# A change to a kernel

A Trainium2 kernel in raw Bass. Each change is traced through the code before it is run; then its result is given, and at the end why.

## The inputs

From the reference program:

~~~python
D_MODEL = 1024
BATCH = 1
SEQ = 256
DEPTH = 1
DEC_BATCH = 8
DEC_SEQ = 16
PAST_LEN = 256
CHUNK = 64
D_MIX = D_MODEL
GDN_HEADS = 4
GDN_HEAD_DIM = 128
GDN_WIDTH = GDN_HEADS * GDN_HEAD_DIM
QKV_CONV_WIDTH = 4
CONF_WIDTH = D_MIX - GDN_WIDTH
DW_CONV_WIDTH = 31
N_EXPERTS = 32
TOP_K = 4
D_EXPERT = 1024
SWIGLU_LIMIT = 7.0
SWIGLU_ALPHA = 1.702
MOE_BLOCK = 128
RMS_EPS = 1e-6
LN_EPS = 1e-5
L2_EPS = 1e-6
QKV_COLS = 3 * GDN_WIDTH
Z_COLS = GDN_WIDTH
BETA_COLS = GDN_HEADS
DECAY_COLS = GDN_HEADS
GLU_COLS = 2 * CONF_WIDTH
D_IN_PROJ = QKV_COLS + Z_COLS + BETA_COLS + DECAY_COLS + GLU_COLS
SPLITS = (QKV_COLS, QKV_COLS + Z_COLS, QKV_COLS + Z_COLS + BETA_COLS,
          QKV_COLS + Z_COLS + BETA_COLS + DECAY_COLS)
kernel_name = "hymba_gdn_conformer_moe_stream_step"
_drawn_inputs = setup_inputs
def setup_inputs(seed: int = 0) -> dict:
    key = jax.random.key(seed)
    ks = jax.random.split(key, 32)
    f32 = jnp.float32
    nrm = lambda k, shape, s: jax.random.normal(k, shape, f32) * s
    dt = jnp.exp(jax.random.uniform(ks[10], (DEPTH, GDN_HEADS), f32, np.log(1e-3), np.log(1e-1)))
    return {
        "x_prompt": nrm(ks[0], (BATCH, SEQ, D_MODEL), 1.0),
        "x_sample": nrm(ks[1], (DEC_BATCH, DEC_SEQ, D_MODEL), 1.0),
        "state_gdn": nrm(ks[2], (DEPTH, DEC_BATCH, GDN_HEADS, GDN_HEAD_DIM, GDN_HEAD_DIM), 0.1),
        "state_qkv_conv": nrm(ks[3], (DEPTH, DEC_BATCH, QKV_CONV_WIDTH - 1, QKV_COLS), 1.0),
        "state_dwconv": nrm(ks[4], (DEPTH, DEC_BATCH, DW_CONV_WIDTH - 1, CONF_WIDTH), 0.5),
        "norm_mix_g": 1.0 + nrm(ks[5], (DEPTH, D_MODEL), 0.02),
        "w_in": nrm(ks[6], (DEPTH, D_MODEL, D_IN_PROJ), D_MODEL ** -0.5),
        "w_conv_qkv": nrm(ks[7], (DEPTH, QKV_CONV_WIDTH, QKV_COLS), QKV_CONV_WIDTH ** -0.5),
        "a_log": jnp.log(jax.random.uniform(ks[8], (DEPTH, GDN_HEADS), f32, 1.0, 16.0)),
        "dt_bias": dt + jnp.log(-jnp.expm1(-dt)),
        "w_onorm": 1.0 + nrm(ks[9], (DEPTH, GDN_HEAD_DIM), 0.02),
        "b_glu": nrm(ks[11], (DEPTH, GLU_COLS), 0.02),
        "w_dw": nrm(ks[12], (DEPTH, DW_CONV_WIDTH, CONF_WIDTH), DW_CONV_WIDTH ** -0.5),
        "b_dw": nrm(ks[13], (DEPTH, CONF_WIDTH), 0.02),
        "ln_g": 1.0 + nrm(ks[14], (DEPTH, CONF_WIDTH), 0.02),
        "ln_b": nrm(ks[15], (DEPTH, CONF_WIDTH), 0.02),
        "w_out": nrm(ks[16], (DEPTH, D_MIX, D_MODEL), D_MIX ** -0.5),
        "norm_ffn_g": 1.0 + nrm(ks[17], (DEPTH, D_MODEL), 0.02),
        "w_router": nrm(ks[18], (DEPTH, D_MODEL, N_EXPERTS), D_MODEL ** -0.5),
        "b_router": nrm(ks[19], (DEPTH, N_EXPERTS), 0.01),
        "w_gate_up": nrm(ks[20], (DEPTH, N_EXPERTS, D_MODEL, 2 * D_EXPERT), D_MODEL ** -0.5),
        "b_gate_up": nrm(ks[21], (DEPTH, N_EXPERTS, 2 * D_EXPERT), 0.01),
        "w_down": nrm(ks[22], (DEPTH, N_EXPERTS, D_EXPERT, D_MODEL), D_EXPERT ** -0.5),
        "b_down": nrm(ks[23], (DEPTH, N_EXPERTS, D_MODEL), 0.01),
        "norm_final_g": 1.0 + nrm(ks[24], (D_MODEL,), 0.02),
    }
def setup_inputs(seed=0):
    import zlib
    import numpy as np
    out = dict(_drawn_inputs(seed))
    spreads = {}
    factors = {'b_gate_up': 8.0, 'b_down': 8.0, 'norm_final_g': 2.842}
    for name, (base, spread) in spreads.items():
        noise = np.random.default_rng([zlib.crc32(name.encode()), seed]).standard_normal(out[name].shape)
        drawn = base * np.exp(spread * noise) if base else spread * noise
        out[name] = __import__('jax').numpy.asarray(drawn.astype(out[name].dtype))
    for name, factor in factors.items():
        out[name] = (out[name] * factor).astype(out[name].dtype)
    return out
~~~

## The kernel

This version passes the check below. Parts that the changes do not touch are left out, as marked.

~~~python
from contextlib import ExitStack
import numpy as np
import concourse.bass as bass
from concourse import mybir
F32 = mybir.dt.float32
BF16 = mybir.dt.bfloat16
I32 = mybir.dt.int32
U32 = mybir.dt.uint32
ALU = mybir.AluOpType
ACT = mybir.ActivationFunctionType
AX_X = mybir.AxisListType.X
P = 128
D = 1024
KD = D // P
NT = 3
# ... lines 16 to 44 left out
LEVELS = 7
S_LEVELS = 4
# ... lines 47 to 54 left out
MATS = ["ones", "ident", "strict", "incl_p", "incl_s", "later_p", "later_s"] + [f"level{l}" for l in range(LEVELS)]
# ... lines 56 to 72 left out
def stream_step(nc, xT, x_prompt, x_sample, state_gdn, hist_q, hist_u, params, consts, w_in, w_out, g_ffn,
                g_final, w_router, w_gate_up, b_gate_up, w_down, b_down,
                y_out, sp_out, ss_out, q_state_out, u_state_out):
    with ExitStack() as ctx:
# ... lines 77 to 162 left out
        g_s, l_s, sg_b, t_s, a_s, actT, actT_wide = (wscratch(512) for _ in range(7))
# ... lines 164 to 240 left out
        s_st = sem("conv_states_staged")
        s_ln, s_xc, s_lsq, s_ln2, s_lroot, s_lnd, s_conf = (sem(x) for x in (
            "ln_sum", "ln_centred", "ln_squared", "ln_sum2", "ln_root", "ln_scaled", "conformer_ready"))
        s_a1, s_gBc, s_dif, s_dT, s_a1d = (sem(x) for x in ("gram_ready", "decay_rows", "decay_diff", "decay_exp", "gram_taken"))
        s_lt, s_e1, s_tr, s_d1 = sem("level_rows"), sem("inverse_start"), sem("inverse_T"), sem("inverse_T_taken")
        s_x, s_xs, s_pq, s_de = sem("level_x"), sem("level_x_taken"), sem("level_pq"), sem("level_done")
        s_vk, s_vke = sem("vk_turned"), sem("vk_taken")
        s_wt, s_wte, s_v, s_ve = sem("w_ready"), sem("w_taken"), sem("vnew_ready"), sem("vnew_taken")
        s_qg, s_t1, s_t1e = sem("q_decayed"), sem("stream_terms"), sem("stream_terms_taken")
        s_o, s_osq, s_ort, s_on = sem("o_ready"), sem("o_squared"), sem("o_root"), sem("o_normed")
        s_ot, s_oTd = sem("o_turned"), sem("oT_ready")
        s_s, s_sd, s_km = sem("state_ready"), sem("state_taken"), sem("k_masked")
        s_mix, s_x2, s_x2q, s_x2r, s_h2 = (sem(x) for x in (
            "mix_ready", "x2_ready", "x2_squared", "x2_root", "h2_ready"))
        s_h2t, s_h2te = sem("h2_turned"), sem("h2T_ready")
        s_lg, s_gx, s_ge = sem("logits_ready"), sem("gate_max"), sem("gate_exp")
        s_m, s_pp, s_hp, s_hp0 = sem("mask_ready"), sem("places_ready"), sem("row_hits_ready"), sem("first_hits_ready")
        s_tabs = sem("tables_ready")
        s_w = [sem(f"w_landed{i}") for i in range(NPART)]
        s_wu, s_whalf = sem("w_used"), sem("w_landed_last_half")
        s_xg4, s_xg5, s_xt4, s_xt5 = (sem(x) for x in ("rows_gathered_low", "rows_gathered_high", "rowsT_low", "rowsT_high"))
        s_up, s_lo = sem("high_and_middle_parts"), sem("rests_and_low_parts")
        H_PARTS = 2 * NT
        s_gnow, s_gcol, s_gcs = sem("unit_gates_ready"), sem("slot_gates_ready"), sem("slot_gates_taken")
        s_gt, s_gtc, s_cmb, s_add = sem("hits_turned"), sem("hitsT_ready"), sem("rows_combined"), sem("rows_added")
        s_sel, s_g, s_sig, s_act = (sem(x) for x in ("sel_ready", "gate_clamped", "sig_ready", "act_ready"))
        s_att, s_atr, s_yc = sem("act_turned"), sem("actT_ready"), sem("y_copied")
        s_gall, s_allT, s_allTe, s_bd = (sem(x) for x in ("gates_final", "gates_all_turned", "gates_all_taken", "b_down_in"))
        x_dve, x_act, x_pe = sem("extra_vector_steps"), sem("extra_scalar_steps"), sem("extra_tensor_steps")
        s_acc = sem("y_ready")
        s_fin = sem("final_squared")
        s_frt = sem("final_root")
        s_stq = sem("states_out")
        s_yout = sem("y_out_stored")
        s_qsq = sem("qk_squared")
        s_cn, s_edk, s_bsplit = sem("lengths_squared"), sem("edges_scaled"), sem("bias_split")
        s_masks, s_causal = sem("masks_rounded"), sem("attention_masked")
        s_bpart, s_brest = sem("bias_parts"), sem("bias_rests")
        s_lin = sem("linear_ready")
        s_dve, s_pool = sem("vector_order"), sem("pool_order")
        s_dec, s_sev, s_smp_done = sem("states_decayed"), sem("state_gain_taken"), sem("sample_states_done")
        s_ones = sem("ones_set")
        s_sout, s_ssout = sem("prompt_state_out"), sem("sample_state_out")
        JOB_BANK = [0, 1, 2, 3, 6, 7, 0, 1, 2, 3, 6, 7, 0, 1, 2, 3, 0, 1, 2, 3, 0, 1, 6, 7]
        DW_STEPS = []
        for i_ in range(0, 12 + DW * CC):
            DW_STEPS += [(c, i_ - AHEAD * c) for c in range(CC) if 0 <= i_ - AHEAD * c < DW]
        NORM_BANK = (4, 6, 7)
        GRAM_BANK = (4, 0, 4)
        N_STAGED = CC + 1
        def taken(j):
# ... lines 292 to 304 stand in the diff
        STATE_BANK = (1, 3, 4, 1, 3, 1, 3, 5)
        FIRST_STATES = 5
        COMBINE_BANK = (2, 3, 4, 5, 0, 1)
        WIDE_COMBINE = (2, 3, 0, 1, 2, 3)
        WIDE_BANK = 3
        V_PLACE, V_ROWS, V_GATES, V_SEL, V_XT, V_CLAMP, V_LIN, V_T, V_ACT, V_ACTT, V_ADD = 1, 2, 3, 4, 5, 6, 7, 8, 9, 10, 16
        A_XT, A_GATEST, A_SIG, A_Y = 1, 2, 3, 5
        T_ROWS, T_GATES, T_ACT, T_COMBINE = 1, 2, 3, 9
        USED = [r + 1 for r in range(GU - 1)] + [GU + 3, GU + 4, GU + 6]
        USES, GATE_UP_DONE, DOWN_DONE = GU + 6, GU + 3, GU + 6
        def x_at(i, each, step):
            return i * each + step
        def halves(x, l, which):
            return x.rearrange("p (g two s) -> p g two s", two=2, s=1 << l)[:, :, which]
        smp4 = s_smp.rearrange("p (b h v) -> p b h v", b=NB, h=H)
        k_only = [flat(vb_, 0), flat(vb_, 1), flat(vb_, 2), flat(kd_, 0), flat(kd_, 1), flat(kbe_, 0), flat(kbe_, 1),
                  flat(kd_, 2)]
        added = [qkvc[:, NT * D + 512 * i:NT * D + 512 * (i + 1)] for i in range(3)]
        block = ctx.enter_context(nc.Block())
        @block.sync
        def _(sp):
            half = KD * T // 2
            sp.dma_start(hT[:, 0:half], xT[:, 0:half]).then_inc(s_xT, 16)
            sp.dma_start(hT[:, half:], xT[:, half:]).then_inc(s_xT2, 16)
            for j in range(4):
                sp.dma_start(wjob[0][:, j], w_in[:, j * KD * P:(j + 1) * KD * P].rearrange("p (k n) -> p k n", k=KD))\
                  .then_inc(s_job0[j], 16)
            def load_win(i):
                sp.dma_start(wbuf[i % 3], w_in[:, i * KD * 512:(i + 1) * KD * 512]).then_inc(s_win[i % 3], 16)
            load_win(1)
            load_win(2)
            sp.dma_start(mats[:, P:len(MATS) * P], consts[:, P:len(MATS) * P]).then_inc(s_cst, 16)
            sp.dma_start(cst[:], consts[:, len(MATS) * P:]).then_inc(s_cst, 16)
            sp.dma_start(s_smp.rearrange("p (b v) -> p b v", v=P), state_gdn.rearrange("b h k v -> k (b h) v"))\
              .then_inc(s_state, 16)
            for n in TILES:
                src = x_prompt[n * P:(n + 1) * P, :] if n < 2 else x_sample
                sp.dma_start(xt3[:, n, :], src).then_inc(s_xt, 16)
            sp.dma_start(gff[:, :], g_ffn.partition_broadcast(P)).then_inc(s_gff, 16)
            for i in range(3, NCHUNK):
                sp.wait_ge(s_proj, 4 * (i - 2))
                load_win(i)
            for a in range(2):
                sp.wait_ge(s_proj, 4 * (NCHUNK - 2 + a))
                sp.dma_start(wbuf[a], w_out[:, a * KD * 512:(a + 1) * KD * 512]).then_inc(s_win[a], 16)
            sp.wait_ge(s_proj, NJ)
            for j in range(3):
                sp.dma_start(braw[NE * j:NE * (j + 1), :], b_gate_up).then_inc(s_bias, 16)
            sp.wait_ge(s_conf, CC)
            sp.wait_ge(s_sout, 16)
# ... lines 355 to 386 left out
            sp.wait_ge(s_tabs, 2)
            n_extra = sp.value_load(tab[0:1, NX:NX + 1], min_val=0, max_val=NX)
            with sp.Fori(0, NX_OUTER) as g:
                with sp.If(g * NX_INNER < n_extra):
                    with sp.Fori(0, NX_INNER) as i0:
                        i = g * NX_INNER + i0
                        with sp.If(i < n_extra):
                            ei = sp.value_load(tab[0:1, bass.ds(i, 1)], min_val=0, max_val=NE - 1)
                            load_expert(sp, ei, lambda s: i * USES + ((NE - 4) * USES + USED[s]))
            for e in (NE - 3, NE - 2):
                number = sp.value_load(expert_no[0:1, e:e + 1], min_val=0, max_val=NE - 1)
                load_expert(sp, number, lambda s: n_extra * USES + ((e - 1) * USES + USED[s]))
            number = sp.value_load(expert_no[0:1, NE - 1:NE], min_val=0, max_val=NE - 1)
            for r in range(NPART):
                sp.wait_ge(s_wu, n_extra * USES + ((NE - 2) * USES + USED[r]))
                load_piece(sp, number, r, 0, GQ if r < GU else DQ // 2 if r == NPART - 1 else DQ)
            load_piece(sp, number, NPART - 1, DQ // 2, DQ, s_whalf)
            for n in TILES:
                sp.wait_ge(s_acc, n + 1)
                sp.dma_start(y_out[n * P:(n + 1) * P, :], xt3[:, n, :]).then_inc(s_yout, 16)
            sp.wait_ge(s_yout, 16 * NT)
        @block.gpsimd
        def _(pool):
            order = Count(s_pool)
            def link(ins):
                pool.wait_ge(s_pool, order.inc(ins))
            pool.memset(mat("ones"), 1.0).then_inc(s_ones, 1)
            pool.memset(epst[:, 0:1], RMS_EPS).then_inc(s_eps, 1)
            pool.memset(epst[:, 1:2], LN_EPS).then_inc(s_eps, 1)
            pool.memset(epst[:, 2:3], L2_EPS).then_inc(s_eps, 1)
            pool.memset(ux3[:, :, 0, 0:DW - 1], 0.0).then_inc(s_ext, 1)
            pool.memset(ux3[:, :, 1, 0:DW - 1 - TS], 0.0).then_inc(s_ext, 1)
            pool.memset(qx3[:, :, 0, 0:QW - 1], 0.0).then_inc(s_ext, 1)
            pool.wait_ge(s_hist, 32)
            for c in range(CC):
                pool.tensor_copy(ux3[:, c, NBP:, 0:DW - 1], hu[:, c]).then_inc(s_ext, 1)
            for c in range(QC):
                pool.tensor_copy(qx3[:, c, NBP:, 0:QW - 1], hq[:, c]).then_inc(s_ext, 1)
            ust4 = ust[:].rearrange("p (c b j) -> p c b j", c=CC, b=9)
            qst4 = qst[:].rearrange("p (c b j) -> p c b j", c=QC, b=9)
            for c in range(CC):
                pool.wait_ge(s_uh, 2 * (c + 1))
                pool.tensor_copy(ust4[:, c], ux3[:, c, NBP - 1:, TS:]).then_inc(s_st, 1)
            pool.wait_ge(s_evac, taken(JZ - 1))
            pool.tensor_copy(qst4, qx3[:, :, NBP - 1:, TS:]).then_inc(s_st, 1)
            pool.wait_ge(s_st, N_STAGED)
            pool.dma_start(q_state_out, qst[:]).then_inc(s_stq, 16)
            pool.dma_start(u_state_out, ust[:]).then_inc(s_stq, 16)
            pool.wait_ge(s_cst, 32)
            for n in TILES:
# ... lines 437 to 444 stand in the diff
                    else:
                        pool.wait_ge(s_x, LT_AT[l - 1, n])
                    pool.tensor_tensor(tile4(lt_, n), tile4(mt_, n), mat4(f"level{l}"), ALU.mult).then_inc(s_lt, 1)
            pool.wait_ge(s_bias, 48)
            pool.wait_ge(s_lt, N_STEPS)
            pool.wait_ge(s_e1, NT)
            pool.wait_ge(s_a1, NT)
            link(pool.tensor_copy(bparts[0:3 * NE], braw[0:3 * NE, :]))
            pool.tensor_tensor(braw[0:3 * NE, :], braw[0:3 * NE, :], bparts[0:3 * NE], ALU.subtract).then_inc(s_brest, 1)
            pool.wait_ge(s_brest, 1)
            pool.wait_ge(s_sd, 2)
            pool.dma_start(sp_out.rearrange("h k v -> k h v"), s_prm.rearrange("p (h v) -> p h v", h=H)).then_inc(s_sout, 16)
            pool.wait_ge(s_t1, 1)
            for b in range(NB):
                pool.tensor_tensor(smp4[:, b], smp4[:, b],
                                   tile4(eg_, 2)[:, :, TS * b + TS - 1:TS * b + TS].to_broadcast([P, H, P]),
                                   ALU.mult).then_inc(s_dec, 1)
            pool.wait_ge(s_v, NT)
            for b in range(NB):
                pool.tensor_scalar(k_only[b], flat(kd_, 2), cst[:, X_BLK + b:X_BLK + b + 1], None,
                                   ALU.mult).then_inc(s_km, 1)
            pool.wait_ge(s_dec, NB)
            for b in range(NB):
                pool.wait_ge(s_sev, b + 1)
                pool.tensor_tensor(smp4[:, b], smp4[:, b], added[b % 3].rearrange("p (h v) -> p h v", h=H),
                                   ALU.add).then_inc(s_smp_done, 1)
            pool.wait_ge(s_smp_done, NB)
            pool.dma_start(ss_out.rearrange("b h k v -> k (b h) v"),
                           s_smp.rearrange("p (b v) -> p b v", v=P)).then_inc(s_ssout, 16)
            pool.wait_ge(s_bpart, 2)
            pool.tensor_tensor(braw[2 * NE:3 * NE, :], braw[2 * NE:3 * NE, :], bparts[2 * NE:3 * NE], ALU.subtract)\
                .then_inc(s_brest, 1)
        @block.scalar
        def _(act):
            act.dma_start(par[:], params).then_inc(s_par, 16)
            act.dma_start(cb[:, 0:CC * NB * 30], hist_u).then_inc(s_hist, 16)
            act.dma_start(cb[:, CC * NB * 30:CC * NB * 30 + QC * NB * 3], hist_q).then_inc(s_hist, 16)
            for k in range(KD):
                act.wait_ge(s_xT if k < KD // 2 else s_xT2, 16)
                act.activation(sq3[:, k], hT3[:, k], ACT.Square).then_inc(s_sq, 1)
            act.wait_ge(s_eps, 3)
            act.wait_ge(s_ssum, 1)
            act.activation(rB, bank[4][:, 0:T], ACT.Sqrt, bias=epst[:, 0:1], scale=1.0 / D).then_inc(s_rt, 1)
            act.wait_ge(s_par, 16)
            def first_sigmoid(c):
                act.wait_ge(s_evd, 2 * c + 2)
                act.activation(oT3[:, c], oT3[:, c], ACT.Sigmoid, bias=col("b_glu", CC + c)).then_inc(s_evac, 1)
            def pasts(c):
                act.wait_ge(s_u, c + 1)
                act.activation(ux3[:, c, 1:NBP, DW - 1 - TS:DW - 1], ux3[:, c, 0:NBP - 1, DW - 1:], ACT.Copy).then_inc(s_uh, 1)
                act.activation(ux3[:, c, 2:NBP, 0:DW - 1 - TS], ux3[:, c, 0:NBP - 2, UE - (DW - 1 - TS):], ACT.Copy)\
                   .then_inc(s_uh, 1)
            def evac(j):
# ... lines 498 to 502 left out
                elif kind == "gb":
                    act.activation(oT3[:, c], ps, ACT.Sigmoid, bias=col("b_glu", CC + c)).then_inc(s_evac, 1)
                elif kind == "z":
# ... lines 506 to 517 left out
            def lengths(g, to):
                for n in TILES:
# ... lines 520 to 536 left out
            evac(5)
            evac(6)
            pasts(2)
            evac(7)
            pasts(3)
            act.wait_ge(s_bag, 3)
            act.activation(beta, bl_, ACT.Sigmoid).then_inc(s_bae, 1)
            act.activation(e1_, ab_, ACT.Exp, scale=-1.0).then_inc(s_bae, 1)
            act.activation(ea[:, 0:H], col("a_log", 0, H), ACT.Exp).then_inc(s_bae, 1)
            act.wait_ge(s_bag, 4)
            act.activation(l1_, e1_, ACT.Ln).then_inc(s_bae, 1)
            evac(8)
            evac(9)
            evac(10)
            silu(0)
            silu(1)
            act.wait_ge(s_cs, 1)
            act.activation(ec, bank[5][:, 32:44], ACT.Exp).then_inc(s_cse, 1)
            act.activation(ed, bank[5][:, 64:76], ACT.Exp).then_inc(s_cse, 1)
            act.activation(gc, bank[5][:, 32:44], ACT.Copy).then_inc(s_cse, 1)
            evac(11)
            evac(12)
            silu(2)
            silu(3)
            evac(13)
            lengths(0, lt_)
            evac(14)
            silu(4)
            silu(5)
            length_roots(0, rk)
            evac(15)
            evac(16)
            silu(6)
            silu(7)
            evac(17)
            lengths(1, mt_)
            evac(18)
            length_roots(1, rq)
            evac(19)
            silu(8)
            silu(9)
            decay_exps(0)
            evac(20)
            evac(21)
            silu(10)
            silu(11)
            decay_exps(1)
            evac(22)
            evac(23)
            decay_exps(2)
            def copy_heads(dst, src, cols, n):
# ... lines 588 to 605 stand in the diff
                        act.wait_ge(s_edk, 1)
                        act.wait_ge(s_st, N_STAGED)
# ... lines 608 to 614 stand in the diff
                       .then_inc(s_lroot, 1)
            for c in range(CC):
                act.wait_ge(s_lnd, c + 1)
                act.activation(cb3[:, c], cb3[:, c], ACT.Silu, bias=col("ln_b", c), scale=col("ln_g", c))\
                   .then_inc(s_conf, 1)
            def v_new(n):
                act.wait_ge(s_v, n + 1)
                act.activation(flat(kbe_, n), bank[1], ACT.Copy).then_inc(s_ve, 1)
            def out_root(n):
                act.wait_ge(s_o, n + 1)
                for h in range(H):
                    act.activation(tile4(at_, n)[:, h], bank[2][:, h * P:(h + 1) * P], ACT.Square,
                                   scale=rq[:, H * n + h:H * n + h + 1], accum_out=ea[:, 4 + h:5 + h]).then_inc(s_osq, 1)
                act.wait_ge(s_osq, H * (n + 1))
                act.activation(y_[:, 0:H], ea[:, 4:8], ACT.Sqrt, bias=epst[:, 0:1], scale=1.0 / P).then_inc(s_ort, 1)
            def second_norm(n):
                act.wait_ge(s_x2, 2 * (n + 1))
                act.activation(h23[:, n], xt3[:, n], ACT.Square, accum_out=ssq[:, n:n + 1]).then_inc(s_x2q, 1)
                act.wait_ge(s_x2q, n + 1)
                act.activation(rr[:, n:n + 1], ssq[:, n:n + 1], ACT.Sqrt, bias=epst[:, 0:1], scale=1.0 / D).then_inc(s_x2r, 1)
            v_new(0)
            for n in (1, 2):
                act.wait_ge(s_wt, n)
                act.activation(flat(x_, n), bank[4 * (n - 1)], ACT.Copy, scale=-1.0).then_inc(s_wte, 1)
            out_root(0)
            act.wait_ge(s_t1, 1)
            for i in range(2):
                act.activation(lt_[:, 512 * i:512 * (i + 1)], bank[5 + i], ACT.Copy).then_inc(s_t1e, 1)
            v_new(1)
            out_root(1)
            second_norm(0)
            v_new(2)
            out_root(2)
            act.wait_ge(s_stq, 32)
            act.dma_start(wr, w_router.rearrange("(k p) e -> p k e", p=P)).then_inc(s_wr, 16)
            act.activation(ones_b, mat("ones"), ACT.Copy).then_inc(s_masks, 1)
            act.activation(strict_b, mat("strict"), ACT.Copy).then_inc(s_masks, 1)
            act.activation(ident_b, mat("ident"), ACT.Copy).then_inc(s_masks, 1)
            second_norm(1)
            def h_first(n):
                act.wait_ge(s_h2t, 2 * n + 1)
                act.activation(hT3[:, 0:4, n * P:(n + 1) * P], bank[2].rearrange("p (k t) -> p k t", k=4),
                               ACT.Copy).then_inc(s_h2te, 1)
            def gains(streams):
                for b in streams:
                    act.wait_ge(s_s, 3 + b)
                    if b >= 3:
                        act.wait_ge(s_smp_done, b - 2)
                    act.activation(added[b % 3], bank[STATE_BANK[b]], ACT.Copy).then_inc(s_sev, 1)
            gains(range(FIRST_STATES))
            act.wait_ge(s_brest, 1)
# ... lines 666 to 676 left out
            for n in TILES:
# ... lines 678 to 696 left out
            def h_split():
                act.wait_ge(s_h2, NT)
                act.wait_ge(s_smp_done, NB)
                for n in TILES:
                    act.activation(h_parts[0][:, n], h2q[:, n], ACT.Copy).then_inc(s_up, 1)
                act.wait_ge(s_lg, NT)
                for n in TILES:
# ... lines 704 to 762 left out
            for n in TILES:
# ... lines 764 to 768 left out
        def _(dve):
# ... lines 770 to 815 left out
            def length_sums(g, squares, x):
                dve.wait_ge(s_qsq, NT * (g + 1))
                for n in TILES:
# ... lines 819 to 843 left out
            dve.wait_ge(s_bag, 2)
            dve.scalar_tensor_tensor(ab_, y_, -1.0, y_, ALU.mult, ALU.max).then_inc(s_bag, 1)
            dw(6)
            dve.wait_ge(s_bae, 2)
            dve.tensor_scalar(e1_, e1_, 1.0, None, ALU.add).then_inc(s_bag, 1)
            dw(6)
            dve.wait_ge(s_bae, 4)
            link(dve.scalar_tensor_tensor(g_, y_, 0.0, l1_, ALU.max, ALU.add))
            dve.scalar_tensor_tensor(by_tile(g_), by_tile(g_), -1.0, ea[:, 0:H].unsqueeze(1).to_broadcast([P, NT, H]),
                                     ALU.mult, ALU.mult).then_inc(s_gates, 1)
            dw(10)
            conv_qkv(0)
            dw(12)
            conv_qkv(2)
            dw(12)
            conv_qkv(4)
            length_sums(0, lt_, rk)
            dw(8)
            dve.wait_ge(s_nroot, 1)
            link(dve.reciprocal(rk, rk))
            dve.tensor_tensor(bk, beta, rk, ALU.mult).then_inc(s_nrm, 1)
            dve.wait_ge(s_cse, 3)
            link(dve.tensor_tensor(bec, beta, ec, ALU.mult))
            link(dve.tensor_tensor(bec, bec, rk, ALU.mult))
            dve.tensor_tensor(ed, ed, rk, ALU.mult).then_inc(s_edk, 1)
            conv_qkv(6)
            dw(len(DW_STEPS) - made[0])
            conv_qkv(8)
            length_sums(1, mt_, rq)
            dve.wait_ge(s_nroot, 2)
            link(dve.reciprocal(rq, rq))
            dve.tensor_scalar(rq, rq, float(P) ** -0.5, None, ALU.mult).then_inc(s_nrm, 1)
            dve.wait_ge(s_cst, 32)
            dve.wait_ge(s_st, N_STAGED)
            for n in TILES:
                if n == 1:
                    conv_qkv(10)
                b0 = GRAM_BANK[n]
                dve.wait_ge(s_gBc, n + 1)
                for h in range(H):
                    dve.tensor_scalar(tile4(x_, n)[:, h], bank[b0][:, h * P:(h + 1) * P], gc[:, H * n + h:H * n + h + 1],
                                      0.0, ALU.subtract, ALU.min).then_inc(s_dif, 1)
                dve.wait_ge(s_dT, n + 1)
                for dst, b in ((mt_, b0 + 2), (at_, b0 + 3)):
                    for h in range(H):
                        order.inc(dve.scalar_tensor_tensor(tile4(dst, n)[:, h], bank[b][:, h * P:(h + 1) * P],
                                                           rk[:, H * n + h:H * n + h + 1], tile4(x_, n)[:, h],
                                                           ALU.mult, ALU.mult))
                dve.wait_ge(s_dve, order.n)
                dve.tensor_tensor(flat(mt_, n), flat(mt_, n), bank[b0 + 1], ALU.mult).then_inc(s_a1d, 1)
# ... lines 894 to 922 stand in the diff
                link(dve.reciprocal(y_[:, 4:8], y_[:, 0:4]))
                link(dve.tensor_tensor(y_[:, 4:8], y_[:, 4:8], rq[:, H * n:H * (n + 1)], ALU.mult))
                for h in range(H):
                    dve.tensor_scalar(tile4(at_, n)[:, h], bank[2][:, h * P:(h + 1) * P], y_[:, 4 + h:5 + h],
                                      None, ALU.mult).then_inc(s_on, 1)
            def gated(n):
                dve.wait_ge(s_ot, n + 1)
                dve.scalar_tensor_tensor(oT3[:, :, n * P:(n + 1) * P], bank[7].rearrange("p (h t) -> p h t", h=H),
                                         col("onorm"), zs3[:, :, n * P:(n + 1) * P], ALU.mult, ALU.mult).then_inc(s_oTd, 1)
            def residual(n):
                for a in range(2):
                    dve.wait_ge(s_mix, 2 * n + a + 1)
                    dve.tensor_tensor(xt3[:, n, a * 512:(a + 1) * 512], xt3[:, n, a * 512:(a + 1) * 512],
                                      bank[OUT_BANK[n][a]], ALU.add).then_inc(s_x2, 1)
            def h_rows(n):
                dve.wait_ge(s_x2r, n + 1)
                link(dve.reciprocal(rr[:, n:n + 1], rr[:, n:n + 1]))
                dve.scalar_tensor_tensor(h23[:, n], xt3[:, n], rr[:, n:n + 1], gff[:, :], ALU.mult, ALU.mult)\
                   .then_inc(s_h2, 1)
            def h_turned(n):
                dve.wait_ge(s_h2t, 2 * n + 2)
                dve.tensor_copy(hT3[:, 4:8, n * P:(n + 1) * P], bank[7].rearrange("p (k t) -> p k t", k=4))\
                   .then_inc(s_h2te, 1)
            dve.wait_ge(s_s, 1)
            dve.tensor_copy(s_prm, bank[3]).then_inc(s_sd, 1)
            normed(0)
            gated(0)
            dve.wait_ge(s_s, 2)
            for h in range(H):
                last = dve.scalar_tensor_tensor(s_prm[:, h * P:(h + 1) * P], s_prm[:, h * P:(h + 1) * P],
                                                tile4(eg_, 1)[:, h, P - 1:P], bank[3][:, h * P:(h + 1) * P],
                                                ALU.mult, ALU.add)
                if h < H - 1:
                    order.inc(last)
            last.then_inc(s_sd, 1)
            normed(1)
            dve.wait_ge(s_xt, 16 * NT)
            residual(0)
            gated(1)
            dve.wait_ge(s_gff, 16)
            h_rows(0)
            normed(2)
            gated(2)
            residual(1)
            h_turned(0)
            h_rows(1)
            iota = cst[:, X_IOTA:X_IOTA + BLK]
            def choose(n):
                dve.wait_ge(s_lg, n + 1)
                link(dve.tensor_tensor(lg[:, n], bank[LOGIT_BANK[n]][:, 0:NE], col("b_router", 0, NE), ALU.add))
# ... lines 973 to 1041 left out
            def h_rest():
                dve.wait_ge(s_xg5, 1)
                for n in TILES:
                    dve.wait_ge(s_up, n + 1)
                    dve.tensor_tensor(h2q[:, n], h2q[:, n], h_parts[0][:, n], ALU.subtract).then_inc(s_lo, 1)
            def h_low():
                for n in TILES:
# ... lines 1049 to 1221 left out
            for n in TILES:
# ... lines 1223 to 1227 left out
        def _(pe):
# ... lines 1229 to 1234 left out
            def bank_free(j):
# ... lines 1236 to 1238 left out
                elif older:
# ... lines 1240 to 1252 left out
            def gate_columns():
                for n in TILES:
# ... lines 1255 to 1258 left out
            def decay_sums():
                pe.wait_ge(s_gates, 1)
                pe.wait_ge(s_cst, 32)
                for n in TILES:
# ... lines 1263 to 1267 left out
            def turn_for_lengths(g, first):
# ... lines 1269 to 1272 left out
                for n in TILES:
# ... lines 1274 to 1276 left out
                        mm = pe.transpose(bank[NORM_BANK[n]][:, h * P:(h + 1) * P], qkv3[:, first + h, n * P:(n + 1) * P], mat("ident"))
                    mm.then_inc(s_kqt, 1)
            def gram(n):
                b0 = GRAM_BANK[n]
                tk = slice(n * P, (n + 1) * P)
                incl = mat("incl_p" if n < 2 else "incl_s")
                for h in range(H):
                    pe.matmul(bank[b0][:, h * P:(h + 1) * P], g_[:, H * n + h:H * n + h + 1].to_broadcast([P, P]), incl,
                              start=True, stop=True)
                for h in range(H):
                    hs = slice(h * P, (h + 1) * P)
                    one = slice(H * n + h, H * n + h + 1)
                    pe.matmul(bank[b0 + 2][:, hs], qkv3[:, H + h, tk], qkv3[:, H + h, tk], start=True, stop=True)
                    pe.matmul(bank[b0 + 3][:, hs], qkv3[:, H + h, tk], qkv3[:, h, tk], start=True, stop=True)
                    mm = pe.matmul(bank[b0 + 1][:, hs], bk[:, one].to_broadcast([P, P]), mat("ident"), start=True, stop=True)
                mm.then_inc(s_a1, 1)
            project_in(0)
            sum_squares()
            for j in range(1, JQ):
                project_in(j)
            gate_columns()
            for j in range(JQ, JQ + 3):
                project_in(j)
            decay_sums()
            for j in range(JQ + 3, JQ + 6):
                project_in(j)
            turn_for_lengths(0, H)
            for j in range(JQ + 6, JQ + 10):
                project_in(j)
            turn_for_lengths(1, 0)
            for j in range(JQ + 10, JZ):
                project_in(j)
            pe.wait_ge(s_nrm, 1)
            pe.wait_ge(s_cse, 3)
            pe.wait_ge(s_qsq, 2 * NT)
            gram(0)
            project_in(JZ)
            project_in(JZ + 1)
            pe.wait_ge(s_evac, taken(JZ + 1))
            gram(1)
            pe.wait_ge(s_a1d, 1)
            project_in(JZ + 2)
            project_in(JZ + 3)
            pe.wait_ge(s_evac, taken(JZ + 3))
            gram(2)
            def turn_vk(n):
                tk = slice(n * P, (n + 1) * P)
                if n:
                    pe.wait_ge(s_vke, 3 * H * n)
                for h in range(H):
                    hs = slice(h * P, (h + 1) * P)
# ... lines 1328 to 1375 stand in the diff
                for h in range(H):
                    mm = pe.matmul(bank[4 * (n - 1)][:, h * P:(h + 1) * P], tile4(kbe_, n)[:, h], tile4(e_, n)[:, h],
                                   start=True, stop=True)
                mm.then_inc(s_wt, 1)
            def own_states():
                pe.wait_ge(s_wte, 2)
                pe.wait_ge(s_qg, 2)
                for h in range(H):
                    out = bank[5 + h // 2].rearrange("p (h g t) -> p h g t", h=2, g=2)[:, h % 2]
                    for b in range(NB):
                        mm = pe.matmul(out[:, :, TS * b:TS * (b + 1)], smp4[:, b, h], qw5[:, :, 2, h, TS * b:TS * (b + 1)],
                                       start=True, stop=True)
                mm.then_inc(s_t1, 1)
            def term(h, g):
                c = (h // 2) * 512 + (h % 2) * 256 + g * P
                return lt_[:, c:c + P]
            def v_new(n):
                if n == 1:
                    pe.wait_ge(s_sd, 1)
                    pe.wait_ge(s_wte, 1)
                if n == 2:
                    pe.wait_ge(s_t1e, 2)
                if n:
                    pe.wait_ge(s_ve, n)
                for h in range(H):
                    hs = slice(h * P, (h + 1) * P)
                    mm = pe.matmul(bank[1][:, hs], tile4(e_, n)[:, h], tile4(vb_, n)[:, h], start=True, stop=(n == 0))
                    if n == 1:
                        mm = pe.matmul(bank[1][:, hs], tile4(x_, n)[:, h], s_prm[:, hs], start=False, stop=True)
                    if n == 2:
                        mm = pe.matmul(bank[1][:, hs], term(h, 1), mat("ident"), start=False, stop=True)
                mm.then_inc(s_v, 1)
            def outputs(n):
                pe.wait_ge(s_causal, n + 1)
                pe.wait_ge(s_ve, n + 1)
                if n == 1:
                    pe.wait_ge(s_qg, 1)
                if n:
                    pe.wait_ge(s_on, H * n)
                for h in range(H):
                    hs = slice(h * P, (h + 1) * P)
                    if n == 1:
                        pe.matmul(bank[2][:, hs], tile4(d_, n)[:, h], s_prm[:, hs], start=True, stop=False)
                    if n == 2:
                        pe.matmul(bank[2][:, hs], term(h, 0), mat("ident"), start=True, stop=False)
                    mm = pe.matmul(bank[2][:, hs], tile4(at_, n)[:, h], tile4(kbe_, n)[:, h], start=(n == 0), stop=True)
                mm.then_inc(s_o, 1)
            def state(n):
                if n:
                    pe.wait_ge(s_sd, n)
# ... lines 1426 to 1518 left out
            def rows(ks, hits, width, extra=False):
                for k in ks:
                    out = bank[4 + k // 4][:, (k % 4) * (BLK if extra else P):][:, 0:width]
                    for n in TILES:
# ... lines 1523 to 1528 left out
            def first_rows():
                for k in range(KD):
                    for n in TILES:
# ... lines 1532 to 1536 left out
            def slot_gates(u, hits, b=2, slots=P):
                pe.wait_ge(s_gnow, u + 1)
                pe.wait_ge(s_hp, u + 1)
                for n in TILES:
# ... lines 1541 to 1544 left out
            def turn_hits(hits, slots=P):
                for n in TILES:
# ... lines 1547 to 1707 left out
            for n in TILES:
# ... lines 1709 to 1720 left out
            with pe.Fori(0, NX_OUTER) as g:
                with pe.If(g * NX_INNER < n_extra):
                    with pe.Fori(0, NX_INNER) as i0:
                        i = g * NX_INNER + i0
                        with pe.If(i < n_extra):
# ... lines 1726 to 1730 left out
                            for n in TILES:
# ... lines 1732 to 1757 left out
def shape_constants():
# ... lines 1759 to 1762 left out
    for l in range(LEVELS):
# ... lines 1764 to 1771 left out
def kernel(x_prompt, x_sample, state_gdn, state_qkv_conv, state_dwconv, norm_mix_g, w_in, w_conv_qkv, a_log, dt_bias,
# ... lines 1773 to 1799 left out
    arrays = {n: np.ascontiguousarray(a) for n, a in arrays.items()}
    nc = bacc.Bacc("TRN2", target_bir_lowering=False, num_devices=1)
    ins = [nc.dram_tensor(f"in_{n}", arrays[n].shape, F32, kind="ExternalInput").ap() for n in INPUTS]
    outs = [nc.dram_tensor(f"out_{n}", s, F32, kind="ExternalOutput").ap() for n, s in OUTPUTS.items()]
# ... lines 1804 to 1811 left out
~~~

## The check

Each version is built for the chip and then run in the instruction-level simulator with its race detector on. The run must end, and the outputs must be finite and agree with the reference within bounds. A version can fail by a data race, a semaphore race, a deadlock, NaN or inf, wrong values, a read of memory that it has not written, or a refusal by the build. The simulator fills memory that was never written with NaN and refuses most reads of bytes that still belong to an earlier tile.

## Change 1, to the kernel above

~~~diff
--- before.py
+++ after.py
@@ -292,13 +292,17 @@
             return 2 + j - 3 if j < JQ else (6 + 3 * (j + 1 - JQ) if j < JZ else 6 + 3 * QC + j + 1 - JZ)
         TILES = range(NT)
         def levels():
-            for l in range(1, LEVELS):
-                yield l, [n for n in TILES if n < 2 or l < S_LEVELS]
-        LT_AT, k_ = {}, 0
-        for l_, ns_ in levels():
-            for n_ in ns_:
+            for step in range(1, LEVELS):
+                yield step, [(n, step) for n in (0, 1)] + [(2, l) for l in (step - 1,) if 0 < l < S_LEVELS]
+        def last_level(n):
+            return LEVELS - 1 if n < 2 else S_LEVELS - 1
+        LT_AT, DONE_AT, N_DONE, k_ = {}, {}, 0, 0
+        for step_, items_ in levels():
+            for n_, l_ in items_:
                 k_ += 1
                 LT_AT[l_, n_] = k_
+                N_DONE += 2 if l_ < last_level(n_) else 1
+                DONE_AT[l_, n_] = N_DONE
         N_STEPS = k_
         OUT_BANK = ((0, 4), (5, 6), (0, 4))
         LOGIT_BANK = (5, 6, 0)
@@ -437,8 +441,8 @@
                 pool.wait_ge(s_a1d, n + 1)
                 pool.tensor_tensor(tile4(at_, n), tile4(at_, n), mat4("incl_p" if n < 2 else "incl_s"), ALU.mult)\
                     .then_inc(s_causal, 1)
-            for l, ns in levels():
-                for n in ns:
+            for _, items in levels():
+                for n, l in items:
                     pool.wait_ge(s_a1d, n + 1)
                     if l == 1:
                         pool.wait_ge(s_e1, n + 1)
@@ -588,18 +592,22 @@
                 for h in range(H):
                     act.activation(dst[:, h], src[:, h * P:(h + 1) * P], ACT.Copy, scale=cols[:, H * n + h:H * n + h + 1])\
                        .then_inc(s_vke, 1)
-            for n in TILES:
+            def start_taken(n):
                 act.wait_ge(s_tr, n + 1)
                 act.activation(flat(d_, n), bank[2 * n], ACT.Copy).then_inc(s_d1, 1)
-            for l, ns in levels():
-                for n in ns:
+            start_taken(0)
+            start_taken(1)
+            for step, items in levels():
+                if step == 2:
+                    start_taken(2)
+                for n, l in items:
                     act.wait_ge(s_x, LT_AT[l, n])
                     act.activation(flat(x_, n), bank[2 * n], ACT.Copy).then_inc(s_xs, 1)
-                if l == 2:
+                if step == 2:
                     for c in range(CC):
                         act.wait_ge(s_xc, c + 1)
                         act.activation(lsq3[:, c], cb3[:, c], ACT.Square).then_inc(s_lsq, 1)
-                n = l - 2
+                n = step - 2
                 if 0 <= n < NT:
                     act.wait_ge(s_vk, n + 1)
                     if n == 0:
@@ -608,7 +616,7 @@
                     copy_heads(tile4(vb_, n), bank[6], beta, n)
                     copy_heads(tile4(kbe_, n), bank[7], bec, n)
                     copy_heads(tile4(kd_, n), bank[7], ed, n)
-                elif l == NT + 2:
+                elif step == NT + 2:
                     act.wait_ge(s_ln2, 1)
                     act.wait_ge(s_stq, 32)
                     act.activation(lroot, bank[6][:, 0:T], ACT.Sqrt, bias=epst[:, 1:2], scale=1.0 / (CC * P))\
@@ -894,29 +902,27 @@
                 dve.wait_ge(s_a1d, n + 1)
                 link(dve.tensor_tensor(tile4(e_, n), tile4(mt_, n), mat4("level0"), ALU.mult))
                 dve.tensor_tensor(tile4(e_, n), mat4("ident"), tile4(e_, n), ALU.subtract).then_inc(s_e1, 1)
-            for l, ns in levels():
-                for n in ns:
+            for step, items in levels():
+                for n, l in items:
                     dve.wait_ge(s_pq, LT_AT[l, n])
-                    if l < LEVELS - 1:
+                    if l < last_level(n):
                         dve.tensor_tensor(halves(flat(d_, n), l, 0), halves(flat(d_, n), l, 0), halves(bank[2 * n], l, 0),
                                           ALU.subtract).then_inc(s_de, 1)
-                    else:
-                        dve.nop().then_inc(s_de, 1)
                     dve.tensor_tensor(halves(flat(e_, n), l, 1), halves(flat(e_, n), l, 1), halves(bank[2 * n + 1], l, 1),
                                       ALU.subtract).then_inc(s_de, 1)
-                if l == 1:
+                if step == 1:
                     dve.wait_ge(s_ln, 1)
                     for c in range(CC):
                         dve.scalar_tensor_tensor(cb3[:, c], bank[6][:, 0:T], -1.0 / (CC * P), cb3[:, c], ALU.mult, ALU.add)\
                            .then_inc(s_xc, 1)
-                if l == NT + 2:
+                if step == NT + 2:
                     dve.wait_ge(s_lroot, 1)
                     dve.wait_ge(s_lsq, CC)
                     link(dve.reciprocal(lroot, lroot))
                     for c in range(CC):
                         dve.tensor_tensor(cb3[:, c], cb3[:, c], lroot, ALU.mult).then_inc(s_lnd, 1)
             for n in (1, 2):
-                dve.wait_ge(s_de, 2 * N_STEPS)
+                dve.wait_ge(s_de, N_DONE)
                 dve.tensor_tensor(tile4(d_, n), qkv3[:, 0:H, n * P:(n + 1) * P], tile4(eg_, n), ALU.mult).then_inc(s_qg, 1)
             def normed(n):
                 dve.wait_ge(s_ort, n + 1)
@@ -1328,48 +1334,52 @@
                     pe.transpose(bank[6][:, hs], qkv3[:, 2 * H + h, tk], mat("ident"))
                     mm = pe.transpose(bank[7][:, hs], qkv3[:, H + h, tk], mat("ident"))
                 mm.then_inc(s_vk, 1)
-            for n in TILES:
+            def turn_start(n):
                 pe.wait_ge(s_e1, max(n + 1, 2))
                 for h in range(H):
                     mm = pe.transpose(bank[2 * n][:, h * P:(h + 1) * P], tile4(e_, n)[:, h], mat("ident"))
                 mm.then_inc(s_tr, 1)
-            for l, ns in levels():
-                for n in ns:
+            turn_start(0)
+            turn_start(1)
+            for step, items in levels():
+                if step == 2:
+                    turn_start(2)
+                for n, l in items:
                     if l == 1:
                         pe.wait_ge(s_d1, n + 1)
                     else:
-                        pe.wait_ge(s_de, 2 * LT_AT[l - 1, n])
+                        pe.wait_ge(s_de, DONE_AT[l - 1, n])
                     pe.wait_ge(s_lt, LT_AT[l, n])
                     for h in range(H):
                         mm = pe.matmul(bank[2 * n][:, h * P:(h + 1) * P], tile4(lt_, n)[:, h], tile4(d_, n)[:, h],
                                        start=True, stop=True)
                     mm.then_inc(s_x, 1)
-                if l == 1:
+                if step == 1:
                     pe.wait_ge(s_dwc, CC)
                     for c in range(CC):
                         mm = pe.matmul(bank[6][:, 0:T], mat("ones"), cb3[:, c], start=(c == 0), stop=(c == CC - 1))
                     mm.then_inc(s_ln, 1)
-                elif l <= NT + 1:
-                    if l == 2:
+                elif step <= NT + 1:
+                    if step == 2:
                         pe.wait_ge(s_silu, QC)
                         pe.wait_ge(s_xc, CC)
-                    turn_vk(l - 2)
-                elif l == NT + 2:
+                    turn_vk(step - 2)
+                elif step == NT + 2:
                     pe.wait_ge(s_vke, 3 * H * NT)
                     for c in range(CC):
                         mm = pe.matmul(bank[6][:, 0:T], mat("ones"), lsq3[:, c], start=(c == 0), stop=(c == CC - 1))
                     mm.then_inc(s_ln2, 1)
-                for n in ns:
+                for n, l in items:
                     pe.wait_ge(s_xs, LT_AT[l, n])
                     for h in range(H):
                         hs = slice(h * P, (h + 1) * P)
-                        if l < LEVELS - 1:
+                        if l < last_level(n):
                             pe.matmul(halves(bank[2 * n][:, hs], l, 0), tile4(e_, n)[:, h], halves(tile4(x_, n)[:, h], l, 0),
                                       start=True, stop=True)
                         mm = pe.matmul(halves(bank[2 * n + 1][:, hs], l, 1), tile4(x_, n)[:, h],
                                        halves(tile4(e_, n)[:, h], l, 1), start=True, stop=True)
                     mm.then_inc(s_pq, 1)
-            pe.wait_ge(s_de, 2 * N_STEPS)
+            pe.wait_ge(s_de, N_DONE)
             pe.wait_ge(s_vke, 3 * H * NT)
             pe.wait_ge(s_state, 16)
             def w_rows(n):
~~~

### Trace

1. Hunks in order.
 - `levels()` yields (step, [(n, l)]), with tile 2 one step late; new `last_level`, `DONE_AT`, `N_DONE`.
 - Pool: level loop unpacks the pairs; touches `lt_`, `mt_`, `s_lt`.
 - Scalar: `start_taken(n)` copies bank 2n to `d_`; tile 2's copy moves to step 2.
 - Scalar: the sqrt branch is keyed on step.
 - Vector: `d_` update skipped at `last_level(n)`, `nop` gone, `s_de` totals change, `s_qg` wait is `N_DONE`.
 - Tensor: `turn_start(2)` moves to step 2; `s_de` waits use `DONE_AT`; P half skipped at `last_level(n)`.

2. The tables by hand, with LEVELS = 7, S_LEVELS = 4.
 - Step 1: (0,1),(1,1), since l = 0 is refused by `0 < l`.
 - Step 2: (0,2),(1,2),(2,1). Step 3: (0,3),(1,3),(2,2). Step 4: (0,4),(1,4),(2,3).
 - Step 5: (0,5),(1,5), since l = 4 fails `l < S_LEVELS`. Step 6: (0,6),(1,6).
 - In key order [l,n], LT_AT: [1,0]=1, [1,1]=2, [2,0]=3, [2,1]=4, [1,2]=5, [3,0]=6, [3,1]=7, [2,2]=8, [4,0]=9, [4,1]=10, [3,2]=11, then 12, 13, 14, 15.
 - N_STEPS = 15; the old lists gave 3·3 + 3·2 = 15 too, so Pool's final `s_lt` wait still holds.
 - DONE_AT: 2, 4, 6, 8, 10, 12, 14, 16, 18, 20, then [3,2]=21, 23, 25, 26, 27. N_DONE = 27.

3. Do Vector's increments match? Each item gives one `s_de` for `d_` if `l < last_level(n)` and one for `e_`. Item (2,3) gives one, (0,6) and (1,6) one each, the other twelve two: 24 + 3 = 27. The walk order equals the table's. Tensor at (0,5) waits DONE_AT[4,0] = 18 and at (2,3) waits DONE_AT[2,2] = 16. Only Vector increments `s_de`, in queue order, so no other increment meets a wait early.

4. Is `d_` of tile 2 needed after level 3? Its only remaining printed writer is the `s_qg` product, after `s_de >= 27`; its last reader before that is the (2,3) X matmul, which precedes that item's `s_pq`. The skipped P half of bank 4 is not read at that level, since both sides use the same test. The inverse in `e_` is still updated.

5. Does the later turn lose an ordering? Formerly `turn_start(2)` waited `s_e1 >= 3` before Tensor wrote bank 6 in the level-1 sum. Now `turn_start(0)` and `(1)` wait only `max(n + 1, 2)` = 2. `gram(2)` has b0 = 4 and fills banks 4 to 7; Vector reads `b0 + 2` = 6 into `mt_`. Could `matmul(bank[6][:, 0:T], ...)` overwrite bank 6 while Vector still reads it? `s_dwc` closes nothing, as the depthwise work ends before the gram loop.

6. Step 1 first runs X matmuls behind `pe.wait_ge(s_lt, LT_AT[l, n])`. The first `s_lt` comes from Pool's level loop, which follows the whole causal loop over TILES with `pool.wait_ge(s_a1d, n + 1)`, last value 3. The third `s_a1d` sits on Vector's product reading bank 5, issued after `dve.wait_ge(s_dve, order.n)` covers the reads of banks 6 and 7; bank 4's readers precede `s_dT`. So `s_lt >= 1` implies every gram(2) read is complete. The bank-6 question closes, and the same edge covers bank 7 in `turn_vk` and banks 4 and 5 for tile 2.

7. What about `x_`? Scalar writes `flat(x_, 0)` at step 1 after `s_x >= 1`, hence after that same `s_a1d >= 3`. Vector's `x_` reads in the gram loop are finished.

8. Tile 2's start. Tensor step 2: `pe.wait_ge(s_e1, 3)`, transposes to bank 4, `s_tr` = 3. Scalar step 2: `act.wait_ge(s_tr, 3)`, copy to `d_`, `s_d1` = 3. Tensor at (2,1): `s_d1 >= 3`, then `s_lt >= 5`, X into bank 4. Scalar's bank-4 read is over by then. P and Q wait `s_xs >= 5`. Vector's first read of that `d_` follows `s_pq >= 5`, which chains back to Scalar's copy.

9. A cycle of waits? Step 1: Tensor X, bank-6 sum, P/Q after `s_xs` 1 and 2. Scalar's X copies need only `s_x`, and it reaches `start_taken(2)` afterwards. Vector takes `s_pq` 1 and 2, then `s_ln`, gives `s_xc`. Tensor step 2 turns tile 2, multiplies after `s_de` 2 and 4, then waits `s_silu` and `s_xc`; silu comes before this stretch on Scalar, and `s_xc` needs no step-2 item. Scalar's `s_lsq` waits on `s_xc` likewise. No cycle here.

10. Pool at step 2: (0,2) waits `s_x >= 1`, (1,2) `>= 2`, (2,1) `s_e1 >= 3`. Step 3's (2,2) waits `s_x >= 5`, given by Tensor in step 2, which needs `s_lt` 5 already issued. Step 5: (0,5) waits `s_x >= 9`. Each reuse of `lt_` follows the matmul that read it.

11. Middle trip, step 4, tile 2, l = 3. Tensor waits `s_de >= 16`: Vector has finished banks 4 and 5 and written `d_`, `e_` of level 2. X to bank 4, `s_x` = 11; Scalar waits 11 and rewrites `x_`, whose level-2 P/Q readers came earlier in Tensor order, which the Trainium skill states is completion order for matmuls. Q then writes bank 5 and Vector updates `e_` for the twenty-first `s_de`.

12. Same-engine hazards: Vector's `e_` update at level l reads level l−1's result, but `s_pq` comes after Tensor waited on the corresponding `s_de`, which carries completion. The removed `nop` carried no wait.

13. Step-keyed extras: `turn_vk(0..2)` at steps 2 to 4, copies with `3 * H * n` waits in the same steps, `s_ln2` and `s_lroot` at step 5. Numbers equal the old ones. The final wait 27 on Tensor precedes `w_rows`, so banks 0 and 4 and all of `e_` are final.

14. Left-out lines might hold another user of `s_de`; none is visible, and both printed users of `2 * N_STEPS` are changed. The riskiest new access is the bank-6 sum without `s_e1 >= 3`, closed by Pool's `s_a1d` wait of 3 before any `s_lt`. No failure is found; a pass is expected.

Verdict before the run: it passes the check (chance of passing: 91 in 100).

### Result

The version passed the check.

## Why change 1 passed

A near version failed with a semaphore race:

~~~text
SemaphoreRace: DVE (I-1756) increments semaphore 161:level_done from 20 to 21 and is not ordered after PE (I-3331)'s wait for it >= 18, which can be met by DVE (I-1750) (incremented it to 17), DVE (I-1751) (incremented it to 18) and also by DVE (I-1750) (incremented it to 17) and this update: on hardware the wait may pass after either.
~~~

From that version to this one:

~~~diff
--- before.py
+++ after.py
@@ -297,9 +297,11 @@
         def last_level(n):
             return LEVELS - 1 if n < 2 else S_LEVELS - 1
-        LT_AT, k_ = {}, 0
+        LT_AT, DONE_AT, N_DONE, k_ = {}, {}, 0, 0
         for step_, items_ in levels():
             for n_, l_ in items_:
                 k_ += 1
                 LT_AT[l_, n_] = k_
+                N_DONE += 2 if l_ < last_level(n_) else 1
+                DONE_AT[l_, n_] = N_DONE
         N_STEPS = k_
         OUT_BANK = ((0, 4), (5, 6), (0, 4))
@@ -907,6 +909,4 @@
                         dve.tensor_tensor(halves(flat(d_, n), l, 0), halves(flat(d_, n), l, 0), halves(bank[2 * n], l, 0),
                                           ALU.subtract).then_inc(s_de, 1)
-                    else:
-                        dve.nop().then_inc(s_de, 1)
                     dve.tensor_tensor(halves(flat(e_, n), l, 1), halves(flat(e_, n), l, 1), halves(bank[2 * n + 1], l, 1),
                                       ALU.subtract).then_inc(s_de, 1)
@@ -923,5 +923,5 @@
                         dve.tensor_tensor(cb3[:, c], cb3[:, c], lroot, ALU.mult).then_inc(s_lnd, 1)
             for n in (1, 2):
-                dve.wait_ge(s_de, 2 * N_STEPS)
+                dve.wait_ge(s_de, N_DONE)
                 dve.tensor_tensor(tile4(d_, n), qkv3[:, 0:H, n * P:(n + 1) * P], tile4(eg_, n), ALU.mult).then_inc(s_qg, 1)
             def normed(n):
@@ -1349,5 +1349,5 @@
                         pe.wait_ge(s_d1, n + 1)
                     else:
-                        pe.wait_ge(s_de, 2 * LT_AT[l - 1, n])
+                        pe.wait_ge(s_de, DONE_AT[l - 1, n])
                     pe.wait_ge(s_lt, LT_AT[l, n])
                     for h in range(H):
@@ -1380,5 +1380,5 @@
                                        halves(tile4(e_, n)[:, h], l, 1), start=True, stop=True)
                     mm.then_inc(s_pq, 1)
-            pe.wait_ge(s_de, 2 * N_STEPS)
+            pe.wait_ge(s_de, N_DONE)
             pe.wait_ge(s_vke, 3 * H * NT)
             pe.wait_ge(s_state, 16)
~~~

The easiest place to break is the `s_de` count once tile 2 stops updating `d_` at level 3. Item 11, `(2,3)`, now gives one increment, 20 to 21, from the `e_` subtraction. It can be issued before Tensor's wait for 18 at `(0,5)`, because `s_pq` 11 comes in step 4 and that wait in step 5. This is harmless: it is an engine instruction on Vector's FIFO queue, behind those giving 17 to 20. `DONE_AT` and `N_DONE` match the missing increment, so the last total is 27.

The near version kept `dve.nop().then_inc(s_de, 1)` as item 11's first increment, and waited `2 * LT_AT[4,0]` = 18. The PSUM skill page states the rule: a nop runs on the sequencer, and its increment can fire while earlier engine work is in flight. The message says the same: the wait for 18 can be met by 17 and 18, or by 17 and the update printed as 20 to 21. I-1756 is that nop: items 1 to 10 give two increments each, so the step from 20 to 21 is item 11's first.

In the kernel before the change, nops stood only at level 6. They followed `s_pq` 14 and 15, which Tensor gave after its level-6 waits up to 26. The only printed waits left were for all 30, so an early nop could not replace a missing increment.

On a chip. No chip run of this version is shown, and a pass in the simulator leaves that open.

The trace in hindsight. The forecast was right. Step 3 decided the count: twelve items of two and three of one make 27, and the waits of 18 and 16 recount correctly. Step 3 rests on "in queue order", which holds here because every remaining `s_de` increment belongs to a Vector engine instruction. Step 12 says only that the removed `nop` "carried no wait"; it does not see that its increment could overtake Vector work, which is what the near run exposes. Step 14 ranks the bank-6 sum riskiest; step 6 closes it through `s_a1d` at 3, and the simulator result agrees. Step 5's `s_dwc` and step 9's silu rest partly on left-out lines. The pass also settles, for the simulator only, step 14's doubt about an unseen user of `s_de`.

To carry over. When work is skipped at the end of one chain while other chains still wait on the same counter, check whether the skipped increment is replaced by a nop, which may fire ahead of engine work, and recount each wait from the increments that engine instructions really give.
